# A change to a kernel

A Trainium2 kernel in raw Bass. Each change is traced through the code before it is run; then its result is given, and at the end why.

## The inputs

From the reference program:

~~~python
D_MODEL = 1024
BATCH = 1
SEQ = 256
DEPTH = 2
N_A_LAYERS = DEPTH // 2
N_B_LAYERS = DEPTH - N_A_LAYERS
RMS_EPS = 1e-6
RWKV_HEAD = 64
RWKV_HEADS = D_MODEL // RWKV_HEAD
LORA_DECAY = 64
LORA_AAA = 64
LORA_MV = 32
LORA_GATE = 160
LNX_EPS = 64e-5
ATT_HEAD = 64
HEADS_PER_GROUP = D_MODEL // ATT_HEAD
DILATED_GROUPS = ((128, 1), (512, 4), (2048, 16))
N_GROUPS = len(DILATED_GROUPS)
BLOCK = 128
ROPE_THETA = 10000.0
Q_WIDTH = N_GROUPS * HEADS_PER_GROUP * ATT_HEAD
O_WIDTH = HEADS_PER_GROUP * ATT_HEAD
D_FF = -(-8 * D_MODEL // (3 * 256)) * 256
kernel_name = "yoco_rwkv7_dilated_window_hybrid"
_drawn_inputs = setup_inputs
def setup_inputs(seed: int = 0) -> dict:
    key = jax.random.key(seed)
    ks = iter(jax.random.split(key, 64))
    D, NA, NB = D_MODEL, N_A_LAYERS, N_B_LAYERS
    nrm = lambda shape, scale: jax.random.normal(next(ks), shape, jnp.float32) * scale
    gain = lambda shape: 1.0 + nrm(shape, 0.02)
    return {
        "x": nrm((BATCH, SEQ, D), 1.0),
        "a_norm_g": gain((NA, D)),
        "a_mu": jax.random.uniform(next(ks), (NA, 6, D), jnp.float32),
        "a_w_r": nrm((NA, D, D), D ** -0.5),
        "a_w_k": nrm((NA, D, D), D ** -0.5),
        "a_w_v": nrm((NA, D, D), D ** -0.5),
        "a_w0": jax.random.uniform(next(ks), (NA, D), jnp.float32, -6.5, -1.5),
        "a_w1": nrm((NA, D, LORA_DECAY), D ** -0.5),
        "a_w2": nrm((NA, LORA_DECAY, D), 0.1 * LORA_DECAY ** -0.5),
        "a_a0": nrm((NA, D), 0.1),
        "a_a1": nrm((NA, D, LORA_AAA), D ** -0.5),
        "a_a2": nrm((NA, LORA_AAA, D), 0.5 * LORA_AAA ** -0.5),
        "a_v0": nrm((NA - 1, D), 0.1),
        "a_v1": nrm((NA - 1, D, LORA_MV), D ** -0.5),
        "a_v2": nrm((NA - 1, LORA_MV, D), 0.5 * LORA_MV ** -0.5),
        "a_g1": nrm((NA, D, LORA_GATE), D ** -0.5),
        "a_g2": nrm((NA, LORA_GATE, D), LORA_GATE ** -0.5),
        "a_k_k": 0.85 + nrm((NA, D), 0.05),
        "a_k_a": 1.0 + nrm((NA, D), 0.05),
        "a_r_k": -0.04 + nrm((NA, RWKV_HEADS, RWKV_HEAD), 0.02),
        "a_lnx_g": gain((NA, D)),
        "a_lnx_b": nrm((NA, D), 0.01),
        "a_w_o": nrm((NA, D, D), D ** -0.5),
        "kv_norm_g": gain((D,)),
        "w_kv": nrm((D, 2 * Q_WIDTH), D ** -0.5),
        "k_norm_g": gain((N_GROUPS, ATT_HEAD)),
        "b_norm_g": gain((NB, D)),
        "b_w_q": nrm((NB, D, Q_WIDTH), D ** -0.5),
        "b_q_norm_g": gain((NB, N_GROUPS, ATT_HEAD)),
        "b_w_o": nrm((NB, O_WIDTH, D), O_WIDTH ** -0.5),
        "f_norm_g": gain((DEPTH, D)),
        "f_w_gu": nrm((DEPTH, D, 2 * D_FF), D ** -0.5),
        "f_w_down": nrm((DEPTH, D_FF, D), D_FF ** -0.5),
    }
def setup_inputs(seed=0):
    import zlib
    import numpy as np
    out = dict(_drawn_inputs(seed))
    spreads = {}
    factors = {'a_w1': 8.0,
     'a_w2': 8.0,
     'a_lnx_g': 5.291,
     'a_lnx_b': 8.0,
     'kv_norm_g': 8.0,
     'k_norm_g': 8.0,
     'b_norm_g': 8.0,
     'b_q_norm_g': 8.0,
     'f_norm_g': 2.877}
    for name, (base, spread) in spreads.items():
        noise = np.random.default_rng([zlib.crc32(name.encode()), seed]).standard_normal(out[name].shape)
        drawn = base * np.exp(spread * noise) if base else spread * noise
        out[name] = __import__('jax').numpy.asarray(drawn.astype(out[name].dtype))
    for name, factor in factors.items():
        out[name] = (out[name] * factor).astype(out[name].dtype)
    return out
~~~

## The kernel

This version passes the check below. Parts that the changes do not touch are left out, as marked.

~~~python
import math
import numpy as np
import concourse.bass as bass
from concourse import mybir
from contextlib import ExitStack
F32 = mybir.dt.float32
I32 = mybir.dt.int32
F32R = mybir.dt.float32r
ALU = mybir.AluOpType
ACT = mybir.ActivationFunctionType
AX = mybir.AxisListType
P = 128
D, T = 1024, 256
KT, RT = D // P, T // P
HD = 64
LW, LG = 64, 160
FF = -(-8 * D // (3 * 256)) * 256
NF = FF // P
# ... lines 19 to 22 left out
LEVELS = 7
# ... lines 24 to 64 left out
def program(nc, ins, out):
    ctx = ExitStack()
    with ctx:
# ... lines 68 to 87 left out
        gsm = sb("gsm", [P, 64])
        first = ExitStack()
        work = first.enter_context(nc.sbuf_tensor("work", [P, WORK], F32))
        def C(name):
            a, n = CAT[name]
            return cst[:, a:a + n]
        ident, halves = C("ident"), C("halves")
# ... lines 95 to 102 left out
        bank = [ctx.enter_context(nc.psum_tensor(f"bank{i}", [P, 512], F32)) for i in range(3)]
        wide = ctx.enter_context(nc.psum_tensor("wide", [P, 1024], F32))
# ... lines 105 to 108 left out
        bank = [b[:, :] for b in bank]
        names = {}
        def S(name):
            if name not in names:
                names[name] = sem(name)
            return names[name]
# ... lines 115 to 117 left out
        M = work[:, 0:8 * 512].rearrange("p (u m t) -> p u m t", u=8, m=4)
        xr, xk, xv = (cv.take(KT * T, "p (k t) -> p k t", k=KT) for _ in range(3))
# ... lines 120 to 129 left out
        Uc = cg.take(8 * HD, "p (u t) -> p u t", u=8)
# ... lines 131 to 133 left out
        ar = cg.take(8 * P, "p (n c m t) -> p n c m t", n=2, c=2, m=2)
# ... lines 135 to 147 left out
        rkr = cg.take(512, "p (n t) -> p n t", n=2)
        bb = sq.rearrange("p n t -> p (n t)")
        kP = cg.take(512, "p (n t) -> p n t", n=2)
        bP = cg.take(512, "p (n t) -> p n t", n=2)
# ... lines 152 to 155 left out
        kPn = cg.take(256, "p (n i) -> p n i", n=2)
        bPn = cg.take(256, "p (n i) -> p n i", n=2)
        Zs = cg.take(256)
        UUs = cg.take(512, "p (c n i) -> p c n i", c=2, n=2)
        St = cg.take(256, "p (n i) -> p n i", n=2)
        oc = kkr.rearrange("p n t -> p (n t)")
        osq = kn
        on = cg.take(512, "p (c n i) -> p c n i", c=2, n=2)
# ... lines 164 to 174 stand in the diff
            return second.enter_context(nc.sbuf_tensor(name, shape, dt))
        wsp = sb2("wsp", [P, 2, 2, 3072], F32R)
        hsp = sb2("hsp", [P, 2, KT * T], F32R)
        asp = sb2("asp", [P, 2, 2, T], F32R)
        fhn = sb2("fhn", [P, RT, D])
# ... lines 180 to 192 left out
        def sbv(name, shape):
            h = sb(name, shape)
            return h[tuple(slice(0, n) for n in shape)]
# ... lines 196 to 225 left out
        s_ident, s_const, s_rows, s_lora = S("ident_loaded"), S("const_loaded"), S("rows_loaded"), S("lora_loaded")
# ... lines 227 to 237 left out
        def _(sp):
            for r in range(RT):
                sp.dma_start(x[:, r, :], ins["x"][0][r * P:(r + 1) * P, :]).then_inc(s_x[r], 16)
            def load_gain(i, src):
                sp.dma_start(gain[:, i, :], src.partition_broadcast(P)).then_inc(s_gain[i], 16)
            sp.dma_start(ident, ins["const"][:, 0:P]).then_inc(s_ident, 16)
# ... lines 244 to 248 left out
            def load_mix(it):
                for i, free in ((1, "pe_k"), (0, "pe_r"), (2, "pe_v")):
# ... lines 251 to 255 left out
                    if it is None and i == 1:
                        sp.dma_start(cst[:, P:NCONST], ins["const"][:, P:NCONST]).then_inc(s_const, 16)
# ... lines 258 to 267 left out
                sp.dma_start(wmix[:, 3, :].rearrange("p (n d) -> p n d", n=2),
                             wo_rows[0 if it is None else it]).then_inc(s_wm[3], 16)
# ... lines 270 to 283 left out
            def ffn(layer):
                base = layer * NF
# ... lines 286 to 311 left out
            for w, n in ((0, "k_norm_g"), (1, "b_q_norm_g")):
                src = ins[n] if w == 0 else ins[n][0]
                sp.dma_start(qkg[:, w], src.partition_broadcast(P)).then_inc(s_qkg, 16)
# ... lines 315 to 329 left out
        def _(pe):
            def mm(o, a, b, start=True, stop=True):
                return pe.matmul(o, a, b, start=start, stop=stop)
# ... lines 333 to 335 left out
            def turn_rows(src, n0, tiles=range(RT)):
                for r in tiles:
                    pe.wait_ge(S(src[1]), n0 + r + 1)
# ... lines 339 to 373 left out
            def project(b, i, src, name, quarters=range(4)):
                for n, k0 in ((v // 2, v % 2 * (KT // 2)) for v in quarters):
                    for k in range(k0, k0 + KT // 2):
                        w = wmix[:, i, :].rearrange("p (k n) -> p k n", k=KT)[:, k, n * P:(n + 1) * P]
                        m = mm(bank[b][:, n * T:(n + 1) * T], w, src[:, k, :], k == 0, k == KT - 1)
                if 3 in quarters:
                    m.then_inc(S(name), 1)
            def turn_output(it, chunks=range(2), b=2):
                pe.wait_ge(S("dve_on"), it * 2 + (chunks[-1] - 1))
                for n in range(2):
                    for c in chunks:
                        m = pe.transpose(bank[b][:, (2 * n + c) * P:(2 * n + c + 1) * P], on[:, c, n, :], ident)
                m.then_inc(S("pe_on"), 1)
            def product_o(it, tiles=range(RT), done=0):
# ... lines 388 to 390 left out
                for r in tiles:
                    for j in range(2):
                        for n in range(2):
                            w = wmix[:, 3, :].rearrange("p (n d) -> p n d", n=2)[:, n, j * 512:(j + 1) * 512]
                            m = mm(bank[WO_BANKS[2 * r + j]], yT[:, n, r * P:(r + 1) * P], w, n == 0, n == 1)
                        m.then_inc(S("pe_wo"), 1)
            def group(it, behind=True, ahead=True):
                def next_keys(v):
                    if ahead:
                        if v == 0:
                            pe.wait_ge(s_wm[1], it * 16 + 32)
                        project(7, 1, xk, "pe_k", [v])
# ... lines 403 to 405 left out
                for n in range(2):
                    mw = mm(bank[0][:, n * T:(n + 1) * T], wa2[0:LW, n * P:(n + 1) * P], twa[0:LW, :])
                    ma = mm(bank[1][:, n * T:(n + 1) * T], wa2[LW:P, n * P:(n + 1) * P], twa[LW:P, :])
# ... lines 409 to 411 left out
                if not behind:
                    pe.wait_ge(S("dve_mix"), 2)
                project(4, 0, xr, "pe_r")
                if behind:
                    turn_output(it)
                pe.wait_ge(S("act_sq"), it + 1)
                mm(bank[3], halves, sq.rearrange("p n t -> p (n t)")).then_inc(S("pe_ss"), 1)
                pe.wait_ge(s_wm[2], it * 16 + 16)
                if not behind:
                    pe.wait_ge(S("dve_mix"), 3)
                early = EARLY if behind else 4
                project(6, 2, xv, "pe_v", range(early - 1))
                if behind:
                    pe.wait_ge(S("act_sa"), it + 1)
                    product_o(it)
                project(6, 2, xv, "pe_v", [early - 1])
# ... lines 428 to 461 stand in the diff
                            m.then_inc(S("pe_g"), 1)
                    elif l == 4:
                        pe.wait_ge(S("act_v"), it + 1)
                        for c in range(2):
                            for n in range(2):
                                m = pe.transpose(bank[6][:, (2 * c + n) * P:(2 * c + n + 1) * P],
                                                 vT[:, n * T + c * P:n * T + (c + 1) * P], ident)
# ... lines 469 to 474 stand in the diff
                for l in range(1, LEVELS - 1):
                    for q in range(2):
                        pe.wait_ge(S("dve_T"), it * 10 + 2 * l + q - 1)
                        for u in range(4 * q, 4 * q + 4):
                            for hb in BLK:
                                m = mm(bank[q][hb, u % 4 * HD:(u % 4 + 1) * HD], M[hb, u, 0, hb], Tc[hb, u, :])
                        m.then_inc(S("pe_X"), 1)
# ... lines 482 to 488 stand in the diff
                            for hb in BLK:
                                m = mm(bank[2 + q][hb, u % 4 * HD:(u % 4 + 1) * HD], Xc[hb, u, :], Uc[hb, u, :])
                        m.then_inc(S("pe_U"), 1)
                    values_fill(l)
                lo, up = BLK
                pe.wait_ge(S("act_g"), it + 1)
                for q in range(2):
                    pe.wait_ge(S("dve_U"), it * 12 + 11 + q)
                    for u in range(4 * q, 4 * q + 4):
                        m = pe.transpose(bank[4 + q][lo, u % 4 * HD:(u % 4 + 1) * HD], Us[lo, u, lo], ident[lo, lo])
                    m.then_inc(S("pe_T"), 1)
                next_keys(0)
                for q in range(2):
                    pe.wait_ge(S("act_T"), it * 2 + q + 1)
                    for u in range(4 * q, 4 * q + 4):
                        m = mm(bank[q][up, u % 4 * HD:(u % 4 + 1) * HD], M[lo, u, 0, up], Tc[lo, u, :])
                    m.then_inc(S("pe_X"), 1)
                for q in range(2):
                    pe.wait_ge(S("dve_X"), it * 12 + 11 + q)
                    for u in range(4 * q, 4 * q + 4):
                        m = mm(bank[2 + q][lo, u % 4 * HD:(u % 4 + 1) * HD], Xc[up, u, :], Us[up, u, up])
# ... lines 510 to 514 left out
                for u in range(4):
                    m = mm(hcols(bank[1], u), Us[:, u, :], hcols(Zs, u))
# ... lines 517 to 519 left out
                for n in range(2):
                    mm(bank[2][:, n * P:(n + 1) * P], kPn[:, n, :], Vn[:, 0, n, :], True, False)
                    m = mm(bank[2][:, n * P:(n + 1) * P], bPn[:, n, :], UUs[:, 0, n, :], False, True)
                m.then_inc(S("pe_S"), 1)
                for u in range(4):
                    hh = slice((u % 2) * HD, (u % 2 + 1) * HD)
                    mm(hcols(bank[3], u), M[:, u, 3, :], Vn[:, 0, u // 2, hh], True, False)
# ... lines 527 to 532 stand in the diff
                        u = 2 * n + h
                        m = mm(hcols(bank[4], u), M[:, 4 + u, 2, :], Vn[:, 1, n, h * HD:(h + 1) * HD], False, h == 1)
                m.then_inc(S("pe_z1"), 1)
                next_keys(2)
                pe.wait_ge(S("act_z"), it * 2 + 2)
                pe.wait_ge(S("act_U"), it * 2 + 2)
                for u in range(4):
                    m = mm(hcols(bank[5], u), Us[:, 4 + u, :], hcols(Zs, u))
                m.then_inc(S("pe_uu"), 1)
                next_keys(3)
                if not ahead:
                    turn_output(NGRP, [0])
                pe.wait_ge(S("act_uu"), it * 2 + 2)
                for n in range(2):
                    mm(bank[6][:, n * P:(n + 1) * P], ar[:, n, 1, 1, :], St[:, n, :], True, False)
                    for h in range(2):
                        u = 2 * n + h
                        hh = slice(h * HD, (h + 1) * HD)
                        o = hcols(bank[6], u)
                        mm(o, M[:, 4 + u, 3, :], Vn[:, 1, n, hh], False, False)
                        m = mm(o, M[:, 4 + u, 1, :], UUs[:, 1, n, hh], False, h == 1)
# ... lines 554 to 556 left out
            project(7, 1, xk, "pe_k")
            pe.wait_ge(S("act_lora"), 4)
            pe.wait_ge(s_const, 16)
            group(0, behind=False)
            for it in range(1, NGRP):
                group(it, ahead=it < NGRP - 1)
            product_o(NGRP, [0])
            keep_clock(8, 4)
            turn_output(NGRP, [1], 3)
            keep_clock(7, 4)
            product_o(NGRP, [1], 1)
            keep_clock(14, 4)
            def ffn(layer):
                base = layer * NF
# ... lines 571 to 575 left out
                def gate_up(f, b, b_free=True):
                    pe.wait_ge(S("dve_gu_lo"), f + (base + 1))
                    if b_free:
                        pe.wait_ge(S("dve_us"), f + (base - 1))
# ... lines 580 to 585 left out
                def down(f, b, first=False, last=False):
                    pe.wait_ge(S("dve_act"), f + (base + 1))
                    pe.wait_ge(S("dve_dn_lo"), f + (base + 1))
# ... lines 589 to 629 left out
            def heads(p, b):
                def project_half(u, tiles=range(RT)):
                    what, h = u // 2, u % 2
                    src = qparts if what == 1 else kparts
# ... lines 634 to 659 left out
                def scores(r):
# ... lines 661 to 665 left out
                    for g in range(NG):
                        for h in range(2):
                            hp = slice(h * HD, (h + 1) * HD)
# ... lines 669 to 735 left out
        def _(act):
            def A(o, i, f, **k):
                return act.activation(o, i, f, **k)
# ... lines 739 to 749 left out
            A(hn[:, 1, :], x[:, 1, :], ACT.Copy, scale=small[:, 5:6]).then_inc(S("act_hn0"), 1)
            act.wait_ge(S("dve_par"), 1)
            for r in range(RT):
                act.wait_ge(S("pe_turned"), 2 * r + 2)
                for q in range(4):
                    m = A(hT[:, 4 + q, r * P:(r + 1) * P], bank[2 * r + 1][:, q * P:(q + 1) * P], ACT.Copy, scale=par[:, 4 + q, NR - 1:NR])
# ... lines 756 to 762 left out
            A(twa[LW:P, :], bank[1][LW:P, 0:T], ACT.Copy).then_inc(S("act_lora"), 1)
# ... lines 764 to 769 left out
            def group(it, behind=True, ahead=True):
                if behind:
# ... lines 772 to 782 left out
                if behind:
                    act.wait_ge(S("dve_on"), it * 2)
                for n in range(2):
                    A(kkr[:, n, :], bank[7][:, n * T:(n + 1) * T], ACT.Copy, scale=pgc(n, "k_k"))
                    m = A(sq[:, n, :], bank[7][:, n * T:(n + 1) * T], ACT.Square, scale=pgc(n, "k_k"))
                m.then_inc(S("act_sq"), 1)
                act.wait_ge(S("dve_G"), it + 1)
                A(E1[:, :, :], Gc[:, :, :], ACT.Exp, scale=-KAPPA).then_inc(S("act_E"), 1)
                A(En.rearrange("p (q t) -> p q t", q=4), Gc[:, :, 1:129], ACT.Exp, scale=KAPPA).then_inc(S("act_E"), 1)
                A(gsm[:, 2:4], gsm[:, 0:2], ACT.Exp, scale=-KAPPA).then_inc(S("act_E"), 1)
# ... lines 793 to 800 stand in the diff
                    act.wait_ge(s_gu[0], 32)
                    A(wsp[:, 1, 0, 0:2048], raw[0][:, 0:2048], ACT.Copy).then_inc(S("act_gu_hi"), 1)
                    act.wait_ge(s_dn[0], 16)
                    A(wsp[:, 1, 0, 2048:3072], raw[0][:, 2048:3072], ACT.Copy).then_inc(S("act_dn_hi"), 1)
                act.wait_ge(S("pe_g"), it + 1)
                if behind:
                    act.wait_ge(S("dve_y"), it)
                A(gT, bank[5], ACT.Copy).then_inc(S("act_g"), 1)
                act.wait_ge(S("pe_tv"), it + 1)
                A(Vn.rearrange("p c n i -> p (c n i)"), bank[6], ACT.Copy).then_inc(S("act_vn"), 1)
                act.wait_ge(S("pe_z0"), it + 1)
                A(Zs, bank[6][:, 0:256], ACT.Copy).then_inc(S("act_z"), 1)
                lo, up = BLK
                for q in range(2):
                    act.wait_ge(S("pe_T"), it * 2 + q + 1)
                    A(Tc[lo, 4 * q:4 * q + 4, :], bank[4 + q][lo, 0:256].rearrange("p (u t) -> p u t", u=4), ACT.Copy).then_inc(S("act_T"), 1)
                for q in range(2):
                    act.wait_ge(S("pe_U"), it * 12 + 11 + q)
                    A(Us[lo, 4 * q:4 * q + 4, up], bank[2 + q][lo, 0:256].rearrange("p (u t) -> p u t", u=4), ACT.Copy).then_inc(S("act_U"), 1)
                for c in range(2):
                    if c == 1 and not ahead:
                        square_output(NGRP, 0)
                    if c == 1:
                        act.wait_ge(S("pe_z1"), it + 1)
                        A(Zs, bank[4][:, 0:256], ACT.Copy).then_inc(S("act_z"), 1)
                    act.wait_ge(S("pe_uu"), it * 2 + c + 1)
                    A(UUs[:, c, :, :].rearrange("p n i -> p (n i)"), bank[(1, 5)[c]][:, 0:256], ACT.Copy).then_inc(S("act_uu"), 1)
                if ahead:
                    square_output(it + 1, 0)
            group(0, behind=False)
            for it in range(1, NGRP):
                group(it, ahead=it < NGRP - 1)
            square_output(NGRP, 1)
            def ffn(layer):
                base = layer * NF
                def gu_hi(f, b, n):
                    act.wait_ge(s_gu[b], n * 32)
                    A(wsp[:, 1 - b, 0, 0:2048], raw[b][:, 0:2048], ACT.Copy).then_inc(S("act_gu_hi"), 1)
                def dn_hi(f, b, n, used=True):
# ... lines 840 to 842 left out
                    A(wsp[:, 1 - b, 0, 2048:3072], raw[b][:, 2048:3072], ACT.Copy).then_inc(S("act_dn_hi"), 1)
                def sides(f, b, used=True):
                    for m_ in range(2):
                        act.wait_ge(S("pe_gu"), f * 2 + (2 * base + m_ + 1))
                        if used:
                            act.wait_ge(S("dve_us" if m_ else "dve_gs"), f + base)
                        A(side[:, m_, :], gu_bank(b, m_)[:, T:2 * T], ACT.Copy).then_inc(S("act_side"), 1)
                def silu(f, b):
                    act.wait_ge(S("dve_gs"), f + (base + 1))
                    A(sg[:, b, :], gsum, ACT.Silu).then_inc(S("act_sg"), 1)
                n0 = layer * (NF // 2)
                def rows_hi(r):
                    for j in range(2):
                        act.wait_ge(S("pe_turned"), (4, 16)[layer] + 2 * r + j + 1)
                        A(hparts[:, 0, 4 * j:4 * j + 4, r * P:(r + 1) * P],
                          bank[2 * r + j].rearrange("p (q t) -> p q t", q=4), ACT.Copy).then_inc(S("act_hsp"), 1)
# ... lines 859 to 887 left out
            def rows_hi(parts, b0, n0):
                for i in range(4):
                    act.wait_ge(S("pe_turned"), n0 + i + 1)
                    r, j = i // 2, i % 2
                    A(parts[:, 0, 4 * j:4 * j + 4, r * P:(r + 1) * P],
                      bank[b0 + i].rearrange("p (q t) -> p q t", q=4), ACT.Copy).then_inc(S("act_aturned"), 1)
            def half_hi(p, u, used=True):
# ... lines 895 to 897 left out
                A(wpj[:, u % 2, 0, :], rawh[u % RAWS], ACT.Copy).then_inc(S("act_w_hi"), 1)
# ... lines 899 to 904 left out
            def heads(p, b, follow=True):
                def copy_raw(w, r):
                    act.wait_ge(S("pe_half"), p * (2 * UNITS) + (4 * w + r + 3))
                    A(akr[:, 2 * w + r, :], bank[r][:, 0:384], ACT.Copy).then_inc(S("act_raw"), 1)
# ... lines 909 to 918 left out
                def copy_p(r, h):
                    act.wait_ge(S("pe_pT"), b * 4 + (2 * r + h + 1))
                    A(pT[r][:, h, :], SCORES[r][h], ACT.Copy).then_inc(S("act_pT"), 1)
                def copy_qk(w, dst):
                    for r in range(RT):
                        act.wait_ge(S("pe_qkT"), p * 4 + (2 * w + r + 1))
                        A(dst[:, :, r * P:(r + 1) * P], QK[w][r][:, 0:384].rearrange("p (g t) -> p g t", g=3),
                          ACT.Copy).then_inc(S("act_qkT"), 1)
                def copy_v(r):
                    act.wait_ge(S("pe_half"), p * (2 * UNITS) + (r + 11))
                    A(Vs[:, r, :], bank[r][:, 0:384], ACT.Copy).then_inc(S("act_Vs"), 1)
                def copy_o(r):
                    act.wait_ge(S("pe_o2"), b * 2 + (r + 1))
                    A(oT[:, b, r * P:(r + 1) * P], OUT[r], ACT.Copy).then_inc(S("act_oT"), 1)
# ... lines 933 to 953 left out
        def _(dve):
            def tt(o, a, b, op):
                return dve.tensor_tensor(o, a, b, op)
# ... lines 957 to 982 left out
            def step(m):
                q.mark(m)
                q.sync()
            step(dve.memset(onec[:, :], 1.0))
            dve.memset(mhalf[:, :], -0.5).then_inc(S("dve_mhalf"), 1)
            def scale_rows(o, gi, count, r, name):
                dve.wait_ge(s_gain[gi], count)
                stt(o[:, r, :], x[:, r, :], small[:, 4 + r:5 + r], gain[:, gi, :], ALU.mult, ALU.mult).then_inc(S(name), 1)
            def norm(n, o, name, gi, count, tiles=range(RT)):
                for r in tiles:
                    dve.wait_ge(S("act_ss"), n * RT + r + 1)
                    dve.tensor_scalar(small[:, 2 + r:3 + r], small[:, r:r + 1], 1.0 / D, RMS_EPS, ALU.mult, ALU.add).then_inc(S("dve_ms"), 1)
                    dve.wait_ge(S("pool_rs"), n * RT + r + 1)
                    scale_rows(o, gi, count, r, name)
            for r in range(RT):
                dve.wait_ge(S("act_ss"), r + 1)
                dve.tensor_scalar(small[:, 2 + r:3 + r], small[:, r:r + 1], 1.0 / D, RMS_EPS, ALU.mult, ALU.add).then_inc(S("dve_ms"), 1)
            dve.wait_ge(S("pool_rs"), 1)
            dve.tensor_scalar(hn[:, 0, :], x[:, 0, :], small[:, 4:5], None, ALU.mult).then_inc(S("dve_hn0"), 1)
# ... lines 1002 to 1032 left out
            dve.wait_ge(s_const, 16)
# ... lines 1034 to 1040 left out
            def low_part(dst, src, hi, done):
                tt(dst, src, hi.bitcast(F32), ALU.subtract).then_inc(S(done), 1)
            def gu_lo(f, b, base):
                dve.wait_ge(S("act_gu_hi"), f + (base + 1))
                low_part(wsp[:, 1 - b, 1, 0:2048], raw[b][:, 0:2048], wsp[:, 1 - b, 0, 0:2048], "dve_gu_lo")
            def norm_output(it, c, meanwhile=None):
# ... lines 1047 to 1054 left out
                tt(occ, o, wide_[0], ALU.subtract).then_inc(S("dve_oc"), 1)
                dve.wait_ge(S("act_osq"), it * 2 + (c - 1))
                step(dve.tensor_reduce(st[3], osq[:, cut].rearrange("p (u i) -> p u i", u=4), AX.X, ALU.add))
                dve.tensor_scalar(st[4], st[3], 1.0 / HD, LNX_EPS, ALU.mult, ALU.add).then_inc(S("dve_var"), 1)
# ... lines 1059 to 1061 left out
                tt(on[:, c, :, :].rearrange("p n (h i) -> p (n h) i", h=2), occ, wide_[1], ALU.mult).then_inc(S("dve_on"), 1)
            def gate_output(it, c=None):
# ... lines 1064 to 1071 left out
                tt(y, y, ga, ALU.mult).then_inc(S("dve_y"), 1)
            def add_output(it, quarters=range(4)):
                for i in quarters:
                    dve.wait_ge(S("pe_wo"), it * 4 + (i - 3))
                    xv_ = x[:, i // 2, (i % 2) * 512:(i % 2 + 1) * 512]
                    tt(xv_, bank[WO_BANKS[i]], xv_, ALU.add).then_inc(S("dve_xadd"), 1)
            def group(it, behind=True, ahead=True):
# ... lines 1079 to 1082 left out
                if behind:
# ... lines 1084 to 1086 left out
                for n in range(2):
                    for c in range(2):
                        m = dve.tensor_tensor_scan(Gs[:, 2 * n + c, 1:129], onec[:, :], sz[:, n, c * P:(c + 1) * P], 0.0, ALU.mult, ALU.add)
                step(m)
                step(tt(Gc[:, :, :], Gs[:, :, :], Gs[:, :, 64:65].broadcast_to([P, 4, 129]), ALU.subtract))
                g0 = Gc.rearrange("p (n c) t -> p n c t", n=2)
                g1 = Gs.rearrange("p (n c) t -> p n c t", n=2)
                tt(gsm[:, 0:2], g0[:, :, 0, 128], g1[:, :, 1, 64], ALU.add).then_inc(S("dve_G"), 1)
                dve.wait_ge(S("act_sa"), it + 1)
                for n in range(2):
                    m = dve.tensor_scalar(t1[:, n, :], sa[:, n, :], pgc(n, "k_a"), pg[:, n, NR:NR + 1], ALU.mult, ALU.add)
                step(m)
                dve.wait_ge(S("pe_k"), it + 1)
                dve.wait_ge(S("act_sq"), it + 1)
                step(tt(flat(kT_), bank[7], flat(t1), ALU.mult))
                dve.wait_ge(S("act_E"), it * 3 + 3)
                tt(v4(flat(kP)), v4(flat(kT_)), v4(En), ALU.mult)
                if behind:
# ... lines 1105 to 1108 left out
                for n in range(2):
                    m = stt(rkr[:, n, :], bank[4][:, n * T:(n + 1) * T], pgc(n, "r_k"), kT_[:, n, :], ALU.mult, ALU.mult)
                m.then_inc(S("dve_rkr"), 1)
                arf = ar.rearrange("p n c m t -> p (n c) m t")
                tt(arf[:, :, 1, :], v4(bank[4]), E1[:, :, 1:129], ALU.mult)
                dve.wait_ge(S("pe_ss"), it + 1)
                dve.tensor_scalar(rn, bank[3], 1e-24, None, ALU.max).then_inc(S("dve_ssm"), 1)
                dve.wait_ge(S("act_nrm"), it + 1)
                step(dve.reciprocal(rn, nrm))
                step(tt(kn, flat(kkr), rn, ALU.mult))
                q.mark(tt(bb, kn, flat(sa), ALU.mult))
                stt(arf[:, :, 0, :], v4(kn), -1.0, E1[:, :, 0:128], ALU.mult, ALU.mult)
                q.sync()
# ... lines 1122 to 1145 stand in the diff
                    for h in range(2):
                        us = slice(4 * h, 4 * h + 4)
                        dve.wait_ge(S("pe_X"), it * 12 + 2 * l + h - 1)
                        tt(Xc[:, us, :], bank[h][:, 0:256].rearrange("p (u t) -> p u t", u=4),
                           levels[:, l:l + 1, :].broadcast_to([P, 4, HD]), ALU.mult).then_inc(S("dve_X"), 1)
                    for h in range(2):
                        us = slice(4 * h, 4 * h + 4)
                        dve.wait_ge(S("pe_U"), it * 12 + 2 * l + h - 1)
                        new = bank[2 + h][:, 0:256].rearrange("p (u t) -> p u t", u=4)
                        if l < LEVELS - 2:
                            tt(Uc[:, us, :], new, Uc[:, us, :], ALU.add).then_inc(S("dve_U"), 1)
                            dve.wait_ge(S("dve_U"), it * 12 + 2 * l + h + 1)
                            turn_blocks(h)
                        else:
                            for hb in BLK:
                                m = tt(Us[hb, us, hb], new[hb], Uc[hb, us, :], ALU.add)
                            m.then_inc(S("dve_U"), 1)
                    if l == 3:
                        dve.wait_ge(S("pe_bonus"), it + 1)
                        dve.wait_ge(S("act_v"), it + 1)
                        tt(bv, bank[7], vT, ALU.mult)
# ... lines 1167 to 1172 left out
                for n in range(2):
                    m = stt(St[:, n, :], bank[2][:, n * P:(n + 1) * P], gsm[:, 2 + n:3 + n], halves, ALU.mult, ALU.mult)
                m.then_inc(S("dve_S"), 1)
                norm_output(it + 1, 0)
            group(0, behind=False)
            for it in range(1, NGRP):
                group(it, ahead=it < NGRP - 1)
            def dn_lo(f, b, base):
                dve.wait_ge(S("act_dn_hi"), f + (base + 1))
# ... lines 1182 to 1185 left out
            gate_output(NGRP, 0)
            norm_output(NGRP, 1, lambda: add_output(NGRP, [0]))
            add_output(NGRP, [1])
            gate_output(NGRP, 1)
            def add_out(i):
                dve.wait_ge(S("pe_awo"), i + 1)
                xv_ = x[:, i // 2, (i % 2) * 512:(i % 2 + 1) * 512]
                tt(xv_, bank[OUT_BANKS[i]], xv_, ALU.add).then_inc(S("dve_awo"), 1)
            def ffn(layer):
                base = layer * NF
# ... lines 1196 to 1220 left out
                def product(f, b, later=True):
                    for m_, (total, done) in enumerate(((gsum, "dve_gs"), (usum, "dve_us"))):
                        dve.wait_ge(S("act_side"), f * 2 + (2 * base + m_ + 1))
                        if later:
                            dve.wait_ge(S("act_sg" if m_ == 0 else "dve_act"), f + base)
                        tt(total, gu_bank(b, m_)[:, 0:T], side[:, m_, :], ALU.add).then_inc(S(done), 1)
                    dve.wait_ge(S("act_sg"), f + (base + 1))
                    dve.wait_ge(S("dve_us"), f + (base + 1))
# ... lines 1229 to 1248 left out
                for i in range(4):
                    dve.wait_ge(S("pe_sums"), 4 * layer + i + 1)
                    xv_ = x[:, i // 2, (i % 2) * 512:(i % 2 + 1) * 512]
                    tt(xv_, bank[i], xv_, ALU.add).then_inc(S("dve_ffn"), 1)
# ... lines 1253 to 1261 left out
            dve.tensor_scalar(small[:, 3:4], small[:, 1:2], 1.0 / D, RMS_EPS, ALU.mult, ALU.add).then_inc(S("dve_ms"), 1)
# ... lines 1263 to 1283 left out
            def heads(p, b, follow=True):
                def mean_squares(w, r):
                    j = 2 * w + r
                    dve.wait_ge(S("act_asq"), p * 4 + (j + 1))
                    dve.tensor_reduce(MS[j % 2], asq.rearrange("p (g d) -> p g d", g=6), AX.X, ALU.add).then_inc(S("dve_ass"), 1)
                    dve.wait_ge(S("dve_ass"), p * 4 + (j + 1))
                    dve.tensor_scalar(MV[j % 2], MS[j % 2], 1.0 / HD, RMS_EPS, ALU.mult, ALU.add).then_inc(S("dve_av"), 1)
                def norm_rotate(w, r):
# ... lines 1292 to 1294 left out
                    tt(akn.rearrange("p g h d -> p (g h) d"), akr[:, j, :].rearrange("p (g d) -> p g d", g=6),
                       rs, ALU.mult).then_inc(S("dve_kn"), 1)
# ... lines 1297 to 1303 left out
                    tt(akr[:, j, :], am1.rearrange("p g h d -> p (g h d)"), am2.rearrange("p g h d -> p (g h d)"), ALU.add).then_inc(S("dve_kr"), 1)
                def mask_max(r, h):
# ... lines 1306 to 1308 left out
                    dve.tensor_tensor_reduce(pr[r][:, h, :], SCORES[r][h], C(f"mask{r}"), 1.0, 3.0 * NEG, ALU.add, ALU.max,
                                             asm[:, i:i + 1]).then_inc(S("dve_sm"), 1)
                    dve.wait_ge(S("dve_sm"), b * 4 + (i + 1))
                    dve.tensor_scalar(asm[:, 4 + i:5 + i], asm[:, i:i + 1], -SCALE, None, ALU.mult).then_inc(S("dve_nm"), 1)
                def normalise(r):
# ... lines 1314 to 1316 left out
                    for h in range(2):
                        i = 2 * r + h
                        dve.tensor_scalar(pr[r][:, h, :], pr[r][:, h, :], asm[:, 12 + i:13 + i], None, ALU.mult).then_inc(S("dve_pn"), 1)
                X, B = p is not None, b is not None
# ... lines 1321 to 1338 left out
        def _(pool):
            pool.wait_ge(S("dve_mhalf"), 1)
            def root(dst, src, n):
                return pool.tensor_tensor(dst, src, mhalf[:, 0:n], ALU.pow)
            def norm_root(n):
                for r in range(RT):
                    pool.wait_ge(S("dve_ms"), n * RT + r + 1)
                    root(small[:, 4 + r:5 + r], small[:, 2 + r:3 + r], 1).then_inc(S("pool_rs"), 1)
            norm_root(0)
            pool.wait_ge(S("dve_mix"), 3)
            pool.memset(work[:, 0:8 * 512], 0.0).then_inc(S("pool_zeros"), 1)
            pool.wait_ge(S("pe_lora"), 3)
# ... lines 1351 to 1357 stand in the diff
            norm_root(1)
            norm_root(2)
            with pool.Fori(0, KT) as p:
                for j in range(4):
                    pool.wait_ge(S("dve_av"), p * 4 + j + 1)
                    root(RS[j % 2], MV[j % 2], 6).then_inc(S("pool_ars"), 1)
# ... lines 1364 to 1367 left out
def kernel(**inputs):
# ... lines 1369 to 1374 left out
    for name in INS + ["const", "rows"]:
        a = {"const": table, "rows": rows}.get(name)
        if a is None:
# ... lines 1378 to 1384 left out
~~~

## The check

Each version is built for the chip and then run in the instruction-level simulator with its race detector on. The run must end, and the outputs must be finite and agree with the reference within bounds. A version can fail by a data race, a semaphore race, a deadlock, NaN or inf, wrong values, a read of memory that it has not written, or a refusal by the build. The simulator fills memory that was never written with NaN and refuses most reads of bytes that still belong to an earlier tile.

## Change 1, to the kernel above

~~~diff
--- before.py
+++ after.py
@@ -164,11 +164,13 @@
         yT = cg.take(512, "p (n t) -> p n t", n=2)
         scratch0 = work[:, WORK - D:WORK]
         tri = C("tri").bitcast(I32).rearrange("p (m t) -> p m t", m=4)
+        first_level = C("levels").bitcast(I32).rearrange("p (l t) -> p l t", l=LEVELS - 1)
         levels = C("levels").rearrange("p (l t) -> p l t", l=LEVELS - 1)
         BLK = (slice(0, HD), slice(HD, P))
         NGRP = D // 256
         WO_BANKS = (0, 1, 5, 7)
         EARLY = 2
+        MB, MK = (3, 4), (2, 5)
         first.close()
         second = ExitStack()
         def sb2(name, shape, dt=F32):
@@ -428,34 +430,35 @@
                 pe.wait_ge(S("dve_scaled"), it + 1)
                 for j, src in enumerate((kP, bP)):
                     for n in range(2):
-                        m = pe.transpose(bank[2][:, (2 * j + n) * P:(2 * j + n + 1) * P], src[:, n, 0:P], ident)
+                        m = pe.transpose(bank[4][:, (2 * j + n) * P:(2 * j + n + 1) * P], src[:, n, 0:P], ident)
                 m.then_inc(S("pe_tk"), 1)
-                for c in range(2):
-                    for nn in range(2):
+                for j in range(4):
+                    if j == 1:
+                        pe.wait_ge(S("act_kn"), it + 1)
+                        if behind:
+                            pe.wait_ge(S("dve_xadd"), it * 4 - 1)
+                    if j > 1:
+                        pe.wait_ge(S("dve_mats"), it * 4 + j - 1)
+                        pe.wait_ge(S("act_mats"), it * 4 + j - 1)
+                    c, nn = j // 2, j % 2
+                    for b, src in ((MB[j % 2], bP), (MK[j % 2], kP)):
                         for h in range(2):
-                            u = 4 * c + 2 * nn + h
-                            if u >= 4:
-                                pe.wait_ge(S("dve_mats"), it * 8 + u - 3)
-                            if u == 2 and behind:
-                                pe.wait_ge(S("dve_xadd"), it * 4 - 1)
-                            if u == 3:
-                                pe.wait_ge(S("act_kn"), it + 1)
-                            b = bank[2 + (u + 1) % 4]
                             hp = slice(h * HD, (h + 1) * HD)
-                            rhs = ar[hp, nn, c, :, :].rearrange("p m t -> p (m t)")
-                            mm(b[:, 0:256], bP[hp, nn, c * P:(c + 1) * P], rhs)
-                            m = mm(b[:, 256:512], kP[hp, nn, c * P:(c + 1) * P], rhs)
-                            m.then_inc(S("pe_mats"), 1)
+                            m = mm(bank[b][:, h * 256:(h + 1) * 256], src[hp, nn, c * P:(c + 1) * P],
+                                   ar[hp, nn, c, :, :].rearrange("p m t -> p (m t)"))
+                        m.then_inc(S("pe_mats"), 1)
                 def values_fill(l):
                     if l == 0:
-                        project(6, 2, xv, "pe_v", range(early, 4))
+                        project(6, 2, xv, "pe_v", range(early, 3))
                     elif l == 1:
-                        pe.wait_ge(S("dve_rkr"), it + 1)
-                        if behind:
-                            pe.wait_ge(S("dve_xadd"), it * 4)
-                        mm(bank[7], halves, rkr.rearrange("p n t -> p (n t)")).then_inc(S("pe_bonus"), 1)
+                        project(6, 2, xv, "pe_v", range(max(early, 3), 4))
                     elif l in (2, 3):
                         n = l - 2
+                        if n == 0:
+                            pe.wait_ge(S("dve_rkr"), it + 1)
+                            if behind:
+                                pe.wait_ge(S("dve_xadd"), it * 4)
+                            mm(bank[7], halves, rkr.rearrange("p n t -> p (n t)")).then_inc(S("pe_bonus"), 1)
                         mm(bank[5][:, n * T:(n + 1) * T], g2s[:, 0, n * P:(n + 1) * P], tg[:, 0, :], True, False)
                         m = mm(bank[5][:, n * T:(n + 1) * T], g2s[0:LG - P, 1, n * P:(n + 1) * P], tg[0:LG - P, 1, :], False, True)
                         if n == 1:
@@ -469,6 +472,7 @@
                         m.then_inc(S("pe_tv"), 1)
                     elif l == 5:
                         pe.wait_ge(S("act_vn"), it + 1)
+                        pe.wait_ge(S("pool_M"), it * 2 + 1)
                         for u in range(4):
                             m = mm(bank[6][:, u * HD:(u + 1) * HD], M[:, u, 2, :], Vn[:, 0, u // 2, (u % 2) * HD:(u % 2 + 1) * HD])
                         m.then_inc(S("pe_z0"), 1)
@@ -482,7 +486,8 @@
                         if l == 1 and q == 0:
                             values_fill(0)
                     if l == 1:
-                        pe.wait_ge(S("dve_mats"), it * 8 + 8)
+                        pe.wait_ge(S("dve_mats"), it * 4 + 4)
+                        pe.wait_ge(S("act_mats"), it * 4 + 4)
                     for q in range(2):
                         pe.wait_ge(S("dve_X"), it * 12 + 2 * l + q - 1)
                         for u in range(4 * q, 4 * q + 4):
@@ -527,6 +532,7 @@
                     m = mm(hcols(bank[3], u), M[:, u, 1, :], UUs[:, 0, u // 2, hh], False, True)
                 m.then_inc(S("pe_o"), 1)
                 pe.wait_ge(S("dve_S"), it + 1)
+                pe.wait_ge(S("pool_M"), it * 2 + 2)
                 for n in range(2):
                     mm(bank[4][:, n * P:(n + 1) * P], ar[:, n, 1, 0, :], St[:, n, :], True, False)
                     for h in range(2):
@@ -793,8 +799,13 @@
                 act.wait_ge(S("dve_ssm"), it + 1)
                 A(nrm, rn, ACT.Sqrt).then_inc(S("act_nrm"), 1)
                 act.wait_ge(S("pe_tk"), it + 1)
-                A(kPn.rearrange("p n i -> p (n i)"), bank[2][:, 0:256], ACT.Copy)
-                A(bPn.rearrange("p n i -> p (n i)"), bank[2][:, 256:512], ACT.Copy).then_inc(S("act_kn"), 1)
+                A(kPn.rearrange("p n i -> p (n i)"), bank[4][:, 0:256], ACT.Copy)
+                A(bPn.rearrange("p n i -> p (n i)"), bank[4][:, 256:512], ACT.Copy).then_inc(S("act_kn"), 1)
+                if not behind:
+                    act.wait_ge(S("pool_zeros"), 2)
+                for j in range(4):
+                    act.wait_ge(S("pe_mats"), it * 8 + (2 * j + 2))
+                    A(M[:, 2 * j:2 * j + 2, 2:4, :], bank[MK[j % 2]].rearrange("p (u m t) -> p u m t", u=2, m=2), ACT.Copy).then_inc(S("act_mats"), 1)
                 act.wait_ge(S("pe_v"), it + 1)
                 A(vT, bank[6], ACT.Copy).then_inc(S("act_v"), 1)
                 if not ahead:
@@ -1122,24 +1133,23 @@
                 tt(flat(bP), bb, En, ALU.mult).then_inc(S("dve_scaled"), 1)
                 if behind:
                     add_output(it)
-                eye2 = C("eye2").rearrange("p (o t) -> p o t", o=1).broadcast_to([P, 4, HD])
                 def turn_blocks(h):
                     dve.transpose(Tc[:, 4 * h:4 * h + 4, :].rearrange("p u t -> p (u t)"),
                                   Uc[:, 4 * h:4 * h + 4, :].rearrange("p u t -> p (u t)")).then_inc(S("dve_T"), 1)
                 if not behind:
                     dve.wait_ge(S("pool_zeros"), 2)
-                for u in range(8):
-                    dve.wait_ge(S("pe_mats"), it * 8 + (u + 1))
-                    dve.memset(gsm[:, 48 + u:49 + u], 0.0)
-                    dve.copy_predicated(M[:, u, :, :], tri, bank[2 + (u + 1) % 4].rearrange("p (m t) -> p m t", m=4)).then_inc(S("dve_mats"), 1)
-                    if u % 4 == 3:
-                        h = u // 4
-                        dve.wait_ge(S("dve_mats"), it * 8 + (u + 1))
+                for j in range(4):
+                    dve.wait_ge(S("pe_mats"), it * 8 + (2 * j + 1))
+                    dve.copy_predicated(M[:, 2 * j:2 * j + 2, 0:2, :], tri.rearrange("p (u m) t -> p u m t", u=2),
+                                        bank[MB[j % 2]].rearrange("p (u m t) -> p u m t", u=2, m=2)).then_inc(S("dve_mats"), 1)
+                    if j % 2 == 1:
+                        h = j // 2
+                        dve.wait_ge(S("dve_mats"), it * 4 + (j + 1))
+                        dve.wait_ge(S("pool_eye"), it + 1)
                         us = slice(4 * h, 4 * h + 4)
                         for hb in BLK:
-                            m = tt(Uc[hb, us, :], M[hb, us, 0, hb], levels[hb, 0:1, :].broadcast_to([HD, 4, HD]), ALU.mult)
-                        step(m)
-                        tt(Uc[:, us, :], Uc[:, us, :], eye2, ALU.add).then_inc(S("dve_U"), 1)
+                            m = dve.copy_predicated(Uc[hb, us, :], first_level[hb, 0:1, :].broadcast_to([HD, 4, HD]), M[hb, us, 0, hb])
+                        m.then_inc(S("dve_U"), 1)
                         dve.wait_ge(S("dve_U"), it * 12 + h + 1)
                         turn_blocks(h)
                 for l in range(1, LEVELS - 1):
@@ -1351,7 +1361,17 @@
             pool.wait_ge(S("pool_zeros"), 1)
             pool.memset(Us[HD:P, :, 0:HD], 0.0).then_inc(S("pool_zeros"), 1)
             pool.wait_ge(S("pool_zeros"), 2)
+            eye2 = C("eye2").rearrange("p (o t) -> p o t", o=1).broadcast_to([P, 8, HD])
+            pool.wait_ge(s_const, 16)
+            pool.tensor_copy(Uc, eye2).then_inc(S("pool_eye"), 1)
             for it in range(NGRP):
+                for h in range(2):
+                    us = slice(4 * h, 4 * h + 4)
+                    pool.wait_ge(S("act_mats"), it * 4 + 2 * h + 2)
+                    pool.affine_select(M[:, us, 2:4, :], M[:, us, 2:4, :], [[0, 4], [1, 2], [1, P]], ALU.is_ge, 0.0, base=-1, channel_multiplier=-1).then_inc(S("pool_M"), 1)
+                if it < NGRP - 1:
+                    pool.wait_ge(S("dve_U"), it * 12 + 12)
+                    pool.tensor_copy(Uc, eye2).then_inc(S("pool_eye"), 1)
                 for c in range(2):
                     pool.wait_ge(S("dve_var"), it * 2 + (c + 1))
                     root(gsm[:, 40 + 4 * c:44 + 4 * c], gsm[:, 32 + 4 * c:36 + 4 * c], 4).then_inc(S("pool_ors"), 1)
~~~

### Trace

1. The diff, hunk by hunk.
 - Setup: adds `first_level` (int32 view of the level masks), `MB=(3,4)`, `MK=(2,5)`.
 - PE: `pe_tk` transposes move from bank 2 to bank 4. The eight per-head products become four trips `j`, with b products in MB and k products in MK, two heads per bank.
 - PE `values_fill`: quarters 2 and 3 split over l=0 and l=1; the bonus product moves to l=2. New waits on `pool_M`, `dve_mats` and `act_mats`.
 - ACT: reads bank 4 for kPn and bPn, then copies MK banks into `M[:, :, 2:4]`.
 - DVE: masks only `M[:, :, 0:2]`; the gsm memset goes; Uc gets a predicated copy over an identity.
 - Pool: writes the identity into Uc and runs `affine_select` on `M[:, us, 2:4, :]`; new semaphores `pool_eye`, `pool_M`.

2. Counts of `pe_mats`. `m.then_inc` stands inside the `(b, src)` loop, giving two per j and eight per group. DVE waits `it*8+2j+1` (1, 3, 5, 7) and ACT waits `it*8+2j+2` (2, 4, 6, 8). In group 1 these are 9 to 16. The b product comes first in each pair, so both counts name the right bank.

3. Bank reuse. j=0 writes banks 3 and 2; j=1 writes 4 and 5; j=2 writes 3 and 2; j=3 writes 4 and 5. j=2 waits `dve_mats` and `act_mats` at it*4+1, and j=3 at it*4+2, so the same bank's last reader has finished. Bank 4 holds the transposes; j=1 waits `act_kn` first. Bank 5 is free once `dve_xadd` is it*4-1, the third of `WO_BANKS`. Banks 2, 3 and 4 are first written after `dve_scaled`, behind the DVE reads of `bank[3]` and `bank[4]`. At l=1 the U products in banks 2 and 3 wait for both counts at it*4+4. That closes the cross-engine reuse.

4. Does each bank take its matmuls from one row tile? Before, `b` was chosen by u, so both matmuls into one bank used the same `hp`. Now:
 `for h in range(2): hp = slice(h * HD, (h + 1) * HD)`
 `m = mm(bank[b][:, h * 256:(h + 1) * 256], src[hp, nn, ...], ar[hp, ...])`
 For j=0, b=3: h=0 has K on partitions 0-63 and writes columns 0-255 of bank 3 on all 128 partitions. h=1 has K on partitions 64-127 and writes columns 256-511 of the same bank and quadrants. Nothing waits between them. The Trainium skill's TensorE page takes the row tile from the operands' start partition and lets matmuls in distinct row groups run concurrently. Its PSUM page says different row tiles may not access one bank at the same time, that software must keep them apart, and that such writes raise the collision error even in one bank × quadrant pair. Disjoint columns do not help. This repeats for banks 2, 4 and 5, and for every j and group.

5. Is that pattern already harmless in printed code? The `for hb in BLK` products write `bank[q][hb, ...]`, so their quadrants differ. The lora pair `mw`, `ma` uses banks 0 and 1. The `pe_T` and following products keep one row half per bank. The `scores` banks are left out. No printed line issues adjacent matmuls from two row tiles into one bank and quadrant, so the suspicion stays open as a bank conflict. It depends on whether the check models concurrency between row tiles.

6. Layout and masks. u = 4c+2nn+h = 2j+h. Bank MB holds (h, m, t), read as `u=2, m=2`, and lands in `M[:, 2j:2j+2, 0:2]`. `tri` viewed as `(u m)` gives entries 0,1 to the first head and 2,3 to the second; these must be strict and inclusive twice. The table is left out. The `affine_select` value is -1 - p + m + t: m=0 keeps t > p and m=1 keeps t ≥ p. The decays `E1[0:128]` and `E1[1:129]` call for the same shapes. The values agree.

7. Uc. Before, Uc = M·level + eye. Now the eye is laid down and M replaces it where the level word is nonzero. 1.0 has nonzero bits and 0.0 has zero bits. If level 0 is the off-diagonal entry of each 2-block, the result is equal; the table is left out. Mask, M and Uc all start at `hb`, so no SBUF inputs in differing quadrants arise.

8. `pool_eye`: one at the start and one per group but the last; DVE waits it+1, so 1 in group 0 and 2 in group 1. Pool rewrites Uc after `dve_U` at it*12+12. `dve_U` gets 2 + 5·2 = 12 per group, and the twelfth comes from the last read of Uc; PE's reads come before through `pe_U`. This closes. The first write of Uc, now by Pool, comes earlier than before; where Uc lies against the start-up buffers is left out.

9. `pool_M`: affine h=0 waits `act_mats` it*4+2, h=1 waits it*4+4. PE waits it*2+1 before `M[:, u, 2, :]` and it*2+2 before `M[:, 4+u, 2, :]`; the reads of plane 3 follow on PE. ACT's next overwrite follows `pe_mats` of the next group, issued after PE passed `pool_M`. In group 0 ACT waits `pool_zeros` 2, so the memset is ordered.

10. Is there a cycle? Pool's affine steps need only ACT copies, which need only `pe_mats`. Then `dve_U` it*12+12 needs PE through l=5, which waits only for `pool_M` it*2+1, already given. Pool's c=1 root waits on a `dve_var` whose `dve_on` precedes `turn_output` and the next group's `dve_scaled`. No cycle.

11. Values fill. With `early`=2: quarters 0, 1, then 2, then 3, the last incrementing `pe_v`. With `early`=4 in group 0: range(3), then [3], then two empty ranges with no increment. Bank 6 sees no other write between quarters 2 and 3. The bonus at l=2 precedes DVE's `pe_bonus` wait at l=3, and needs nothing from it. Bank 5 for gates at l=2 follows the `act_mats` it*4+4 wait.

12. The removed memset wrote `gsm[:, 48+u]`, and no printed line reads its zeros. DVE orders its own read of M by `dve_mats` it*4+j+1. GpSimd touches only SBUF here, so the PSUM rule holds; ACT writes fp32 to SBUF.

13. Weighing. Semaphore counts, masks and cross-engine reuse close. One fault remains: at j=0 of group 0, two unordered matmuls from row tiles 0 and 64 write one PSUM bank in the same quadrants. It would be met before any later effect. The doubt is whether the detector covers two TensorE row tiles. The forecast is a PSUM bank conflict.

Verdict before the run: it fails with a data race (chance of passing: 45 in 100).

### Result

The version failed with a data race.

~~~text
PsumBankConflict: PSUM bank conflict (core 0): PE WRITE(wide) and the earlier PE WRITE(wide) both use PSUM bank 3, partitions 0-31, and nothing orders them: the earlier instruction is PE instruction #114 and engine PE is only synchronized with PE instructions through #93. PSUM collision: two Tensor Engine matmuls from different row tiles (stationary operands at SBUF partitions 0 and 64, tiling mode 64x128) write the same PSUM bank quadrant (partitions 0-127 and 0-127) without ordering. The PE array runs different row tiles of one tiling mode concurrently; on trn2 this is NRT error 1004 (PSUM_COLLISION) at 4 or more fp32 columns per matmul and silently wrong sums at 1-2 columns.
Prior Instruction I-506 :  PE Matmult out=[dt.float32@wide_set:[[1024, 128], [1, 256]]] in=[dt.float32@work_set+14336:[[28000, 64], [1, 256]], dt.float32@work_set+21516:[[28000, 64], [1, 128]]] start_tensor_calc=True stop_tensor_calc=True tile_size=(64, 128) tile_position=(0, 0) 
Current Instruction I-507 :  PE Matmult out=[dt.float32@wide_set+256:[[1024, 128], [1, 256]]] in=[dt.float32@work_set+1806336:[[28000, 64], [1, 256]], dt.float32@work_set+1813516:[[28000, 64], [1, 128]]] start_tensor_calc=True stop_tensor_calc=True tile_size=(64, 128) tile_position=(64, 0)  update:S[pe_mats]++1
~~~

## Trying a fix

Step 4 found this fault. I-506 and I-507 are the j=0 b products for h=0 and h=1, at rows 0 and 64, writing columns 0 and 256 of bank 3. A repair must give every bank one row tile per trip; pairing nn instead of h does so for MB and MK without a wait.

~~~diff
--- before.py
+++ after.py
@@ -441,9 +441,9 @@
                         pe.wait_ge(S("dve_mats"), it * 4 + j - 1)
                         pe.wait_ge(S("act_mats"), it * 4 + j - 1)
-                    c, nn = j // 2, j % 2
+                    c, h = j // 2, j % 2
+                    hp = slice(h * HD, (h + 1) * HD)
                     for b, src in ((MB[j % 2], bP), (MK[j % 2], kP)):
-                        for h in range(2):
-                            hp = slice(h * HD, (h + 1) * HD)
-                            m = mm(bank[b][:, h * 256:(h + 1) * 256], src[hp, nn, c * P:(c + 1) * P],
+                        for nn in range(2):
+                            m = mm(bank[b][:, nn * 256:(nn + 1) * 256], src[hp, nn, c * P:(c + 1) * P],
                                    ar[hp, nn, c, :, :].rearrange("p m t -> p (m t)"))
                         m.then_inc(S("pe_mats"), 1)
@@ -806,5 +806,6 @@
                 for j in range(4):
                     act.wait_ge(S("pe_mats"), it * 8 + (2 * j + 2))
-                    A(M[:, 2 * j:2 * j + 2, 2:4, :], bank[MK[j % 2]].rearrange("p (u m t) -> p u m t", u=2, m=2), ACT.Copy).then_inc(S("act_mats"), 1)
+                    mk = M[:, 4 * (j // 2):4 * (j // 2) + 4, 2:4, :].rearrange("p (n h) m t -> p n h m t", n=2)[:, :, j % 2, :, :]
+                    A(mk, bank[MK[j % 2]].rearrange("p (u m t) -> p u m t", u=2, m=2), ACT.Copy).then_inc(S("act_mats"), 1)
                 act.wait_ge(S("pe_v"), it + 1)
                 A(vT, bank[6], ACT.Copy).then_inc(S("act_v"), 1)
@@ -1141,5 +1142,6 @@
                 for j in range(4):
                     dve.wait_ge(S("pe_mats"), it * 8 + (2 * j + 1))
-                    dve.copy_predicated(M[:, 2 * j:2 * j + 2, 0:2, :], tri.rearrange("p (u m) t -> p u m t", u=2),
+                    mb = M[:, 4 * (j // 2):4 * (j // 2) + 4, 0:2, :].rearrange("p (n h) m t -> p n h m t", n=2)[:, :, j % 2, :, :]
+                    dve.copy_predicated(mb, tri.rearrange("p (u m) t -> p u m t", u=2),
                                         bank[MB[j % 2]].rearrange("p (u m t) -> p u m t", u=2, m=2)).then_inc(S("dve_mats"), 1)
                     if j % 2 == 1:
~~~

Banks 3 and 2 now take only row tile 0, banks 4 and 5 only row tile 64, within these products. Column block nn lands at u = 4c+2nn+h in both copies. Trips 0 and 1 still complete heads 0 to 3, so every count stays valid. The risks are the strided view of M being refused and a hidden fault, most likely the early Pool write of Uc over start-up buffers. Passing is somewhat more likely than not. Chance of passing: 66 in 100.

The patched version passed the check.

The pass confirms that one row tile per bank and trip cures the conflict; the patched version was not run on a chip. The "must" in the text before the patch is too strong: a wait on PE for the first head's matmul to complete, put before the second head's matmul, would also order them. The patch adds no wait and gives up no part of the change. The worry over `Uc` rested on left-out placement. No hunk was run alone.

## Why change 1 failed

The rule that decides is in the Trainium skill's PSUM page: different row tiles may not access one bank at the same time, and software has to keep them apart. Before the change, `bank[2 + (u + 1) % 4]` gave both matmuls into a bank the same `hp`, and reuse waited for `dve_mats`.

A chip is harmed too: the skill gives error 1004 at four or more fp32 columns per matmul, and here there are 256.

The trace in hindsight. The forecast was right, and by the real cause. Step 4 decided it, naming bank 3, row tiles 0 and 64 and the missing wait. The result settles the doubt of steps 5 and 13: the detector does cover two TensorE row tiles.

Step 10 gives false reasons. "ACT copies, which need only `pe_mats`": in group 0 ACT also waits `pool_zeros` 2, and in every group `pe_tk`. "needs PE through l=5, which waits only for `pool_M` it*2+1": PE also waits `dve_T`, `dve_X` and others, and that `pool_M` wait sits in `values_fill(5)`, after the `pe_U` increments of l=5. Its finding of no cycle is borne out: the patched version keeps these waits and ran to the end.

Steps 6, 7 and 8 leaned on left-out mask tables and buffer placement, and step 10's `dve_var` order on left-out DVE lines; the patched version passed with all of these unchanged.

To carry over. When matmuls are regrouped so that several share one PSUM bank, list for each bank the start partition of the operands and the tiling mode of every matmul that writes it, and require that matmuls from different row tiles of one tiling mode into one bank and quadrant have a wait or an explicit drain between them, even where the columns are disjoint.
